# Two-layer trunk: attention with feed-forward, then gated recurrence with mixture of experts

A Trainium2 kernel in Tile, and a series of changes to it. Each change is traced through the code, then its result is given.

The kernel carries 256 tokens, as two blocks of 128 partitions, through two layers; the second has eight experts of seven steps each, 56 steps in all, and the expert loop makes one more pass to finish the last. `Stream` loads weights ahead of use into `raw` tiles, `slab` pairs, or lent or extra tiles, and splits most pieces into a float32r high and low part in the four-slot tags `whi` and `wlo`. `mm3` sums three products of these parts in PSUM, on banks of the tags `acc`, `mm` and `tr`. `ws.room` bounds how many loaded, unsplit entries may sit in `raw` tiles and `slab` pairs, so that the 17 `slab` slots also serve `x3s`, `ple` and `late_experts`. The framework derives the semaphores from each tile's readers and writers, and `tc.issue_after` adds scheduling edges.

## The inputs

The reference program's inputs, by name, type and shape:

~~~text
x: float32 [1, 256, 1024]
p: float32 [2, 1, 256, 256]
ln_mix_g: float32 [2, 1024]
ln_mix_b: float32 [2, 1024]
ln_ffn_g: float32 [2, 1024]
ln_ffn_b: float32 [2, 1024]
ple_w: float32 [2, 256, 1024]
ple_gate_w: float32 [2, 1024, 1024]
fox_w_in: float32 [1, 1024, 3088]
fox_b_f: float32 [1, 16]
fox_w_out: float32 [1, 1024, 1024]
lru_w_in: float32 [1, 1024, 2560]
lru_conv_w: float32 [1, 4, 1280]
lru_conv_b: float32 [1, 1280]
lru_w_a: float32 [1, 10, 128, 128]
lru_b_a: float32 [1, 1280]
lru_w_x: float32 [1, 10, 128, 128]
lru_b_x: float32 [1, 1280]
lru_lambda: float32 [1, 1280]
lru_w_out: float32 [1, 1280, 1024]
cv_w_in: float32 [0, 1024, 2048]
cv_b_in: float32 [0, 2048]
cv_dw_w: float32 [0, 31, 1024]
cv_dw_b: float32 [0, 1024]
cv_ln_g: float32 [0, 1024]
cv_ln_b: float32 [0, 1024]
cv_w_out: float32 [0, 1024, 1024]
cv_b_out: float32 [0, 1024]
gdn_w_in: float32 [0, 1024, 4112]
gdn_conv_w: float32 [0, 4, 3072]
gdn_a_log: float32 [0, 8]
gdn_dt_bias: float32 [0, 8]
gdn_norm_g: float32 [0, 128]
gdn_w_out: float32 [0, 1024, 1024]
ffn_w_gu: float32 [1, 1024, 5632]
ffn_w_down: float32 [1, 2816, 1024]
moe_w_router: float32 [1, 1024, 8]
moe_b_router: float32 [1, 8]
moe_w_gu: float32 [1, 8, 1024, 7168]
moe_w_down: float32 [1, 8, 3584, 1024]
~~~

## The kernel

This version passes the check below. Parts that the changes do not touch are left out, as marked.

~~~python
from contextlib import ExitStack
import concourse.bass as bass
import concourse.tile as tile
from concourse import mybir
from concourse._compat import with_exitstack
F32 = mybir.dt.float32
F32R = mybir.dt.float32r
BF16 = mybir.dt.bfloat16
I32 = mybir.dt.int32
U32 = mybir.dt.uint32
AF = mybir.ActivationFunctionType
ALU = mybir.AluOpType
AX = mybir.AxisListType
PSUM = bass.MemoryType.PSUM
P = 128
S = 256
NT = S // P
D = 1024
KD = D // P
ALPHA = 4 ** 0.25
LN_EPS = 1e-5
HEADS = 16
DH = 64
D_FF = 2816
PLE = 256
LRU_W = 1280
LRU_B = LRU_W // P
N_EXP = 8
D_EXP = 3584
NG = D_EXP // 512
CAP = 128
NEG = -1.0e30
N_RAW = 8
N_PIECE = 4
N_SLAB = 17
LATE_STEP = 26
class Stream:
    def __init__(self, nc, pool, slab):
        self.nc, self.pool, self.slab = nc, pool, slab
        self.todo, self.raws, self.parts = [], [], []
        self.used = 0
        self.limit = None
        self.lent, self.extra = {}, {}
        self.n_raw, self.n_slab, self.where = N_RAW, 0, []
    def add(self, src, lo=None, loads=1, split=True):
        self.todo.append((src, lo or (self.nc.vector,) * 2, loads, split))
    def room(self, n_raw, n_slab):
        self.n_raw, self.n_slab = n_raw, n_slab
        self.ahead()
    def lend(self, i, alloc):
        self.lent[i] = alloc
    def _load_one(self, where="raw"):
        i = len(self.raws)
        if i in self.lent:
            where = "lent"
        src, _, loads, _ = self.todo[i]
        m, n = src.shape[1:]
        half = m // 2
        alloc = self.lent[i] if where == "lent" else self.extra.get(where)
        tile_ = alloc() if alloc else None
        if where == "slab":
            halves, loads = [self.slab([P, half, n]) for _ in range(2)], 2
        elif isinstance(tile_, list):
            halves, loads = [t.rearrange("p (m n) -> p m n", m=half) for t in tile_], 2
        else:
            if tile_ is None:
                tile_ = self.pool.tile([P, 2048], F32, tag="raw", name=f"raw{i}", bufs=N_RAW)
            whole = tile_.rearrange("p (m n) -> p m n", m=m)
            halves = [whole[:, q * half:(q + 1) * half, :] for q in range(2)]
        if loads == 1:
            self.nc.sync.dma_start(whole, src)
        else:
            for q in range(2):
                self.nc.sync.dma_start(halves[q], src[:, q * half:(q + 1) * half, :])
        self.where.append(where)
        self.raws.append(halves)
    def split_into(self, alloc, n):
        for _ in range(n):
            while len(self.raws) * 2 <= len(self.parts):
                self._load_one()
            self._split_one(alloc)
    def _split_one(self, alloc=None):
        nc, n = self.nc, len(self.parts)
        i, q = divmod(n, 2)
        src, lo_engine, _, split = self.todo[i]
        if not split:
            self.parts.append(None)
            return
        half = src.shape[1] // 2
        shape = [P, half, src.shape[2]]
        if alloc is None:
            hi = self.pool.tile(shape, F32R, tag="whi", name=f"whi{n}", bufs=N_PIECE)
            lo = self.pool.tile(shape, F32R, tag="wlo", name=f"wlo{n}", bufs=N_PIECE)
        else:
            hi, lo = alloc(shape, F32R), alloc(shape, F32R)
        piece = self.raws[i][q]
        nc.scalar.copy(hi, piece)
        lo_engine[q].tensor_sub(lo, piece, hi.bitcast(F32))
        self.parts.append((hi, lo))
        if q:
            self.raws[i] = None
    def ahead(self):
        n = len(self.todo)
        while len(self.raws) < n:
            waiting = self.where[self.used + N_PIECE // 2:]
            free = [w for w in self.extra if w not in waiting]
            if len(self.raws) in self.lent:
                self._load_one()
            elif free:
                self._load_one(free[0])
            elif waiting.count("raw") < self.n_raw:
                self._load_one()
            elif waiting.count("slab") < self.n_slab:
                self._load_one("slab")
            else:
                break
        upto = min(2 * n, 2 * self.used + max(N_PIECE, 2))
        if self.limit is not None:
            upto = min(upto, max(self.limit, 2 * self.used + 2))
        while len(self.parts) < upto:
            self._split_one()
    def take_raw(self):
        self.ahead()
        halves, self.raws[self.used] = self.raws[self.used], None
        self.used += 1
        return halves
    def take(self):
        self.ahead()
        i = 2 * self.used
        halves = self.parts[i], self.parts[i + 1]
        self.parts[i] = self.parts[i + 1] = None
        half = self.todo[self.used][0].shape[1] // 2
        self.used += 1
        def w(k):
            hi, lo = halves[k // half]
            return hi[:, k % half, :], lo[:, k % half, :]
        return w
@with_exitstack
def hybrid_trunk_kernel(ctx: ExitStack, tc: tile.TileContext, x, p, ln_mix_g, ln_mix_b, ln_ffn_g, ln_ffn_b,
# ... lines 140 to 143 left out
    V, A, T, G = nc.vector, nc.scalar, nc.tensor, nc.gpsimd
    consts = ctx.enter_context(tc.tile_pool(name="consts", bufs=1))
    keep = ctx.enter_context(tc.tile_pool(name="keep", bufs=1))
    wpool = ctx.enter_context(tc.tile_pool(name="wpool", bufs=1))
    ps = ctx.enter_context(tc.tile_pool(name="ps", bufs=1, space=PSUM))
    act = ctx.enter_context(tc.tile_pool(name="act", bufs=1))
    uid = [0]
    def nm(s):
        uid[0] += 1
        return f"{s}_{uid[0]}"
    def bank(tag):
        return ps.tile([P, 512], F32, tag=tag, name=nm(tag), bufs={"acc": 4, "mm": 2, "tr": 2}[tag])
    def slab(shape, dt=F32):
        return act.tile(shape, dt, tag="slab", name=nm("slab"), bufs=N_SLAB)
    def x_tile():
        return keep.tile([P, D], F32, tag="x", name=nm("x"), bufs=NT)
    def aux(shape, dt=F32, tag="aux"):
        return keep.tile(shape, dt, tag=tag, name=nm(tag), bufs=1)
    def z_tile(i, shape=(P, D), dt=F32):
        return keep.tile(list(shape), dt, tag=f"z{i}", name=nm("z"), bufs=1)
    HALF = [slice(0, 512), slice(512, 1024)]
    TOK = [slice(0, P), slice(P, 2 * P)]
    ws = Stream(nc, wpool, slab)
    def cols(w, c, n=256):
        return w[:, c:c + n].rearrange("(k p) n -> p k n", p=P)
    def rows(w, r):
        return w[r:r + 2 * P, :].rearrange("(k p) n -> p k n", p=P)
    def moe_cols(e, up, j, h):
        c = up * D_EXP + 512 * j
        return moe_w_gu[0, e][512 * h:512 * (h + 1), c:c + 512].rearrange("(k p) n -> p k n", p=P)
    def add_ple(i):
        ws.add(rows(ple_w[i], 0), split=False)
    def add_gate(i):
        for c in range(4):
            ws.add(cols(ple_gate_w[i], 256 * c), None if c > 1 else (G, G))
    for g in range(2):
        for part in range(3):
            for c in range(2):
                ws.add(cols(fox_w_in[0], part * D + g * 512 + c * 256), loads=1 if g + part + c else 2)
    for c in range(4):
        ws.add(rows(fox_w_out[0], 256 * c))
    add_ple(0)
    NJ = D_FF // 256
    for j in range(NJ):
        ws.add(cols(ffn_w_gu[0], 256 * j), None if j else (G, G))
        ws.add(cols(ffn_w_gu[0], D_FF + 256 * j))
        if 0 < j < NJ - 1:
            ws.add(rows(ffn_w_down[0], 256 * (j - 1)))
    for j in (NJ - 2, NJ - 1):
        ws.add(rows(ffn_w_down[0], 256 * j))
    add_gate(0)
    for j in range(5):
        ws.add(cols(lru_w_in[0], LRU_W + 256 * j))
    for j in range(5):
        ws.add(cols(lru_w_in[0], 256 * j))
    for j in range(5):
        ws.add(rows(lru_w_out[0], 256 * j), None if j else (G, G))
    LAST = N_EXP * NG
    def add_gu(s, up, halves=(0, 1)):
        if s < LAST:
            for h in halves:
                ws.add(moe_cols(s // NG, up, s % NG, h), (G, G) if s + up == 0 else (V, V if up + h else G))
    def add_down(s):
        if s:
            e, j = divmod(s - 1, NG)
            ws.add(rows(moe_w_down[0, e], 512 * j))
            ws.add(rows(moe_w_down[0, e], 512 * j + 256), loads=2 if s == LAST else 1)
    add_ple(1)
    FIRST_MOE = len(ws.todo)
    for s in range(LAST + 1):
        add_gu(s, 0)
        add_gu(s, 1, (0, 1) if s == LAST - 1 else (0,))
        add_down(s)
        if s != LAST - 1:
# ... lines 218 to 220 left out
    for tb in range(NT):
        t = x_tile()
        for n in range(2):
            nc.sync.dma_start(t[:, HALF[n]], x[0, TOK[tb], HALF[n]])
        xcur.append(t)
    scratch = aux([P, 2, D])
# ... lines 227 to 230 left out
    bf = consts.tile([HEADS, 1], F32, name="bf")
# ... lines 232 to 234 left out
    ident_r = consts.tile([P, P], F32R, name="ident_r")
    V.tensor_scalar(ident_r, diff_i, 0.0, None, op0=ALU.is_equal)
    ident = ident_r.bitcast(F32)
    ident_b = consts.tile([P, P], BF16, name="ident_b")
# ... lines 239 to 243 left out
    before = consts.tile([P, P], BF16, name="before")
    V.tensor_scalar(before, diff_i, 0.0, None, op0=ALU.is_gt)
    ones_b = consts.tile([P, P], BF16, name="ones_b")
# ... lines 247 to 251 left out
    slots = consts.tile([P, N_EXP], F32, name="slots")
    V.tensor_copy(slots, slot_i[:, 0:N_EXP])
    slots1 = consts.tile([P, P], F32, name="slots1")
    V.tensor_scalar_add(slots1, slot_i, 1.0)
    nhalf = consts.tile([P, 1], F32, name="nhalf")
    G.memset(nhalf, -0.5)
    def splits_after(*ins):
        with ExitStack() as st:
            for i in ins:
                st.enter_context(tc.issue_after(i.ins))
            ws.limit = None
            ws.ahead()
    def transposed(get, tb, dst):
        b = bank("tr")
        for k in range(4):
            T.transpose(b[:, k * P:(k + 1) * P], get(k), ident)
        bv = b.rearrange("p (k t) -> p k t", k=4)
        hi, lo = dst
        return (A.copy(hi[:, :, TOK[tb]], bv),
                V.tensor_sub(lo[:, :, TOK[tb]], bv, hi[:, :, TOK[tb]].bitcast(F32)))
    def new_xT():
        return [(slab([P, 4, S], F32R), slab([P, 4, S], F32R)) for _ in range(2)]
    def x_transpose(xt, tb, dst, half=None):
        for h in range(2) if half is None else (half,):
            ins = transposed(lambda k: xt[:, h * 512 + k * P:h * 512 + (k + 1) * P], tb, dst[h])
        return ins
    def mm3(o, lh, ll, rh, rl, first, last):
        T.matmul(o, lh, rh, start=first, stop=False)
        T.matmul(o, lh, rl, start=False, stop=False)
        return T.matmul(o, ll, rh, start=False, stop=last)
    def tok_cols(o, xT, w, tb, k0=0, nk=KD, first=True, last=True):
        for k in range(nk):
            xh, xl = xT[(k0 + k) // 4]
            kk = (k0 + k) % 4
            mm3(o, xh[:, kk, TOK[tb]], xl[:, kk, TOK[tb]], *w(k), first and k == 0, last and k == nk - 1)
    def feat_cols(o, xT, w, c, k0=0, nk=KD, first=True, last=True):
        sl = slice(c * P, (c + 1) * P)
        for k in range(k0, k0 + nk):
            xh, xl = xT[k // 4]
            hi, lo = w(k)
            ins = mm3(o, hi[:, sl], lo[:, sl], xh[:, k % 4, :], xl[:, k % 4, :],
                      first and k == k0, last and k == k0 + nk - 1)
        return ins
    def row_chunks(accs, parts, tb, first, last, by_half=False):
        n_p = len(parts)
        order = [(q, n) for q in range(n_p) for n in range(2)]
        for q, n in sorted(order, key=lambda t: t[1]) if by_half else order:
            yh, yl, w = parts[q]
            for k in range(2):
                hi, lo = w(k)
                mm3(accs[n], yh[:, k, TOK[tb]], yl[:, k, TOK[tb]], hi[:, HALF[n]], lo[:, HALF[n]],
                    first and q == 0 and k == 0, last and q == n_p - 1 and k == 1)
    ln_gb = {}
    def load_ln(key, g, b, tiles=None):
        if tiles is None:
            t = aux([P, 2, D])
            tiles = t[:, 0, :], t[:, 1, :]
        for t, v in zip(tiles, (g, b)):
            nc.sync.dma_start(t, v.rearrange("(o d) -> o d", o=1).broadcast_to([P, D]))
        ln_gb[key] = tiles
    def norm_stats(t, n, st):
        V.bn_stats(st[:, n, :], t[:, HALF[n]])
    def norm_apply(t, st, key):
        g, b = ln_gb[key]
        mv = keep.tile([P, 2], F32, tag="lnmv", name=nm("lnmv"), bufs=2)
        V.bn_aggr(mv, st)
        rstd = keep.tile([P, 1], F32, tag="lnrs", name=nm("lnrs"), bufs=2)
        G.tensor_scalar_add(rstd, mv[:, 1:2], LN_EPS)
        ins = G.tensor_tensor(rstd, rstd, nhalf, op=ALU.pow)
        for ns in HALF:
            V.scalar_tensor_tensor(t[:, ns], t[:, ns], mv[:, 0:1], g[:, ns], op0=ALU.subtract, op1=ALU.mult)
        for ns in HALF:
            last = V.scalar_tensor_tensor(t[:, ns], t[:, ns], rstd, b[:, ns], op0=ALU.mult, op1=ALU.add)
        return ins, last
    def new_stats():
        return keep.tile([P, 2, 6], F32, tag="lnst", name=nm("lnst"), bufs=2)
    def residual_norm(accs, xt, key):
        t, st = xt, new_stats()
        for n in range(2):
            V.scalar_tensor_tensor(t[:, HALF[n]], t[:, HALF[n]], ALPHA, accs[n], op0=ALU.mult, op1=ALU.add)
            norm_stats(t, n, st)
        return t, norm_apply(t, st, key)[0]
    def p_load(i, t):
        for tb in range(NT):
            nc.sync.dma_start(t[:, tb * PLE:(tb + 1) * PLE], p[i, 0, TOK[tb], :])
        return t
    def p_transpose(pt, t):
        ts = [pt[:, tb * PLE:(tb + 1) * PLE] for tb in range(NT)]
        b = bank("tr")
        for tb in range(NT):
            for k in range(2):
                T.transpose(b[:, k * S + tb * P:k * S + (tb + 1) * P], ts[tb][:, k * P:(k + 1) * P], ident)
        t = t.rearrange("p (k t) -> p k t", k=2)
        A.copy(t, b.rearrange("p (k t) -> p k t", k=2))
        return t
    def ple_proj(pT, new):
        w = ws.take_raw()
        r = []
        for tb in range(NT):
            r.append(new())
            for n in range(2):
                b = bank("mm")
                for k in range(2):
                    ins = T.matmul(b, pT[:, k, TOK[tb]], w[k][:, 0, HALF[n]], start=k == 0, stop=k == 1)
                A.copy(r[tb][:, HALF[n]], b)
                yield r, ins
    def ple_gate(xs, xT, ple, new_sg, done, short_end=False):
        for n in range(2):
            w0, w1 = ws.take(), ws.take()
# ... lines 361 to 402 left out
    ap = att.enter_context(tc.tile_pool(name="att", bufs=1))
    def log_forget():
        fz_ps = bank("tr")
        fzv = fz_ps[:, 0:NT * HEADS].rearrange("p (t h) -> p t h", t=NT)
        for tb in range(NT):
            T.transpose(fzv[:, tb, :], fzT[:, TOK[tb]], ident[:HEADS, :HEADS])
        w = NT * HEADS
        fz, logf, *tmp = (scratch[:, 6 * P + w * i:6 * P + w * (i + 1)].rearrange("p (t h) -> p t h", t=NT)
                          for i in range(7))
        V.tensor_copy(fz, fzv)
        l1 = log1p_exp_neg(fz, tmp)
        V.scalar_tensor_tensor(logf, fz, 0.0, l1, op0=ALU.min, op1=ALU.subtract)
        return logf
    def cumulate(logf):
        cb = bank("tr")
        T.matmul(cb[:HEADS, 0:S], logf[:, 0, :], triu_ones, start=True, stop=False)
        T.matmul(cb[:HEADS, P:S], logf[:, 1, :], triu_ones[:, 0:P], start=False, stop=True)
        V.tensor_copy(cT, cb[:HEADS, 0:S])
        A.mul(ncT, cb[:HEADS, 0:S], -1.0)
# ... lines 422 to 465 left out
    def attend(g, qkv):
# ... lines 467 to 470 left out
        def scores(i):
            tb, h0, hp = groups[i]
            kw = (tb + 1) * P
            if h0 == 0:
                nmx[tb] = ap.tile([P, 8], F32, tag="nmx", name=nm("nmx"), bufs=2)
                ssum[tb] = ap.tile([P, 8], F32, tag="ssum", name=nm("ssum"), bufs=2)
# ... lines 477 to 484 left out
            pr[i] = ap.tile([P, hp, kw], F32, tag="pr", name=nm("pr"), bufs=3)
# ... lines 486 to 489 left out
        def transposes(i):
            nonlocal pz
            tb, h0, hp = groups[i]
            nk = tb + 1
            pb = bank("tr")
            pv = pb.rearrange("p (h k q) -> p h k q", h=hp, k=nk)
            for h in range(hp):
                for k in range(nk):
                    T.transpose(pv[:, h, k, :], pr[i][:, h, k * P:(k + 1) * P], ident)
            pz = z_tile(i // 2 % 2) if i % 2 == 0 else pz
            prT[i] = pz[:, i % 2 * 512:(i % 2 + 1) * 512].rearrange("p (h k q) -> p h k q", h=hp, k=nk)
            V.tensor_copy(prT[i], pv)
        def sums(i):
# ... lines 503 to 511 left out
            if h0 + hp == 8:
                rs = ap.tile([P, 8], F32, tag="rs", name=nm("rs"), bufs=2)
# ... lines 514 to 526 left out
    def weave(main, others):
        for _ in main:
            next(others, None)
# ... lines 530 to 543 left out
    ch = consts.tile([P, 80], F32, name="ch")
# ... lines 545 to 547 left out
    sp8 = consts.tile([P, LRU_B], F32, name="sp8")
# ... lines 549 to 554 left out
    def half_parts(yT, c, w):
        hi, lo = yT[c // 2]
        k = 2 * (c % 2)
        return hi[:, k:k + 2, :], lo[:, k:k + 2, :], w
    def accumulators():
        return [[bank("acc") for _ in range(2)] for _ in range(NT)]
# ... lines 561 to 596 left out
    wr_raw = consts.tile([P, KD, N_EXP], F32, name="wr_raw")
    nc.sync.dma_start(wr_raw, moe_w_router[0].rearrange("(k p) n -> p k n", p=P))
    br = consts.tile([N_EXP, 1], F32, name="br")
# ... lines 600 to 608 left out
    fp = ff.enter_context(tc.tile_pool(name="ff", bufs=1))
    accs = accumulators()
    sy = aux([P, 4, 2, S], tag="y")
    h_set = [z_tile(i, (P, 2, 2, S), F32R) for i in range(2)] + [fp.tile([P, 2, 2, S], F32R, name="h_set")]
# ... lines 613 to 666 left out
    lp = lru.enter_context(tc.tile_pool(name="lru", bufs=1))
    p1 = lp.tile([P, D], F32, name="p1")
    pT = p_transpose(p_load(1, p1[:, 0:512]), p1[:, 512:])
    GRP = [range(0, 4), range(4, 8), range(8, 10)]
    def blocks():
        t = [slab([P, 4, S]) for _ in range(3)]
        return t, [t[c // 4][:, c % 4, :] for c in range(LRU_B)]
# ... lines 674 to 677 left out
    def scans(q):
        n = len(GRP[q])
        V.tensor_mul(it[q][:, 0:n, :], it[q][:, 0:n, :], rt[q][:, 0:n, :])
        for c in GRP[q]:
            V.tensor_tensor_scan(rs_[c], us[c], is_[c], 0.0, op0=ALU.mult, op1=ALU.add)
    def gates(c):
        b = bank("tr")
        T.matmul(b[:, 0:S], wax[c // 4][:, 0, c % 4, :], us[c], start=True, stop=True)
        T.matmul(b[:, S:2 * S], wax[c // 4][:, 1, c % 4, :], us[c], start=True, stop=True)
        A.activation(rs_[c], b[:, 0:S], AF.Sigmoid, bias=ch[:, 50 + c:51 + c])
        sig.append(A.activation(is_[c], b[:, S:2 * S], AF.Sigmoid, bias=ch[:, 60 + c:61 + c]))
        G.tensor_mul(is_[c], is_[c], us[c])
        V.tensor_scalar_mul(rs_[c], rs_[c], sp8[:, c:c + 1])
# ... lines 691 to 713 left out
    for j, tag in enumerate(("acc", "mm", "mm", "tr", "tr")):
# ... lines 715 to 722 left out
        if j in (1, 2):
            with tc.issue_after(sig[-1].ins):
                for q, grp in ((0, GRP[0]),) if j == 1 else ((1, GRP[1]), (2, GRP[2])):
                    n = len(grp)
                    u, m = ut[q][:, 0:n, :], rt[q][:, 0:n, :]
                    A.activation(u, m, AF.Exp)
                    sq = slab([P, 4, S])
                    sig.append(A.activation(sq[:, 0:n, :], m, AF.Tanh, scale=-1.0))
                    G.tensor_mul(m, u, u)
                    V.scalar_tensor_tensor(m, m, 1.0, sq[:, 0:n, :], op0=ALU.add, op1=ALU.mult)
        if j == 3:
            with tc.issue_after(sig[-1].ins):
                for q, grp in enumerate(GRP):
                    n = len(grp)
                    m = rt[q][:, 0:n, :]
                    sq_i = A.activation(m, m, AF.Sqrt)
            scans(0)
    ws.room(N_RAW - 2, 3)
    accs = accumulators()
    parts = []
    yy = aux([P, 2, 2, 2, S], F32R, tag="y")
    ges = lp.tile([P, 2, 2, S], F32, tag="x3T", name="ges", bufs=1)
    for j in range(5):
        yh, yl = yy[:, j % 2, 0, :, :], yy[:, j % 2, 1, :, :]
        ge = ges[:, j % 2, :, :]
        gv = gate_ps[j].rearrange("p (t s) -> p t s", t=2)
        with tc.issue_after(sq_i.ins):
            A.activation(ge, gv, AF.Gelu_apprx_tanh)
        for t in range(2):
            V.tensor_mul(ge[:, t, :], ge[:, t, :], rs_[2 * j + t])
        A.copy(yh, ge)
        V.tensor_sub(yl, ge, yh.bitcast(F32))
        if j < 2:
            scans(j + 1)
        if j == 2:
            ws.room(N_RAW - 2, 5)
        if j == 3:
            ws.limit = 2 * ws.used + 5
        parts.append((yh, yl, ws.take()))
        if j < 3:
            for tb in range(NT):
                row_chunks(accs[tb], parts, tb, j == 0, False)
            parts = []
    def persist(shape, dt, name):
        return consts.tile(shape, dt, name=name)
# ... lines 768 to 771 left out
    cnt = persist([1, N_EXP + 1], I32, "cnt")
    x3 = []
    def route_logits(tb):
        x3T = lp.tile([P, KD, P], F32, tag="x3T", name=nm("x3T"), bufs=1)
        for h in range(2):
            b = bank("tr")
            for k in range(4):
                t_i = T.transpose(b[:, k * P:(k + 1) * P], x3[tb][:, h * 512 + k * P:h * 512 + (k + 1) * P], ident)
            bv = b.rearrange("p (k t) -> p k t", k=4)
            evac.append((V.tensor_copy if h else A.copy)(x3T[:, 4 * h:4 * h + 4, :], bv))
        lgT_ps = bank("tr")
        for k in range(KD):
            T.matmul(lgT_ps[0:N_EXP, 0:P], wr_raw[:, k, :], x3T[:, k, :], start=k == 0, stop=k == KD - 1)
        lgT = p1[0:N_EXP, tb * P:(tb + 1) * P]
        V.tensor_scalar(lgT, lgT_ps[0:N_EXP, 0:P], br, None, op0=ALU.add)
        lg_ps = bank("tr")
        return lg_ps, t_i, T.transpose(lg_ps[:, 0:N_EXP], lgT, ident[0:N_EXP, 0:N_EXP])
    def route(tb, lg_ps):
        def small(s, w=N_EXP, dt=F32):
            return consts.tile([P, w], dt, tag=s, name=nm(s), bufs=2)
        lg = small("lg")
        V.tensor_copy(lg, lg_ps[:, 0:N_EXP])
        mx, ix, ixf = small("mx"), small("ix", dt=U32), small("ixf")
        V.max(mx, lg)
        V.max_index(ix, mx, lg)
        V.tensor_copy(ixf, ix)
        s1, s2 = small("s1"), small("s2")
        V.tensor_scalar(s2, slots[:, 0:N_EXP], ixf[:, 1:2], None, op0=ALU.is_equal)
        V.scalar_tensor_tensor(sel[:, tb, :], slots[:, 0:N_EXP], ixf[:, 0:1], s2, op0=ALU.is_equal, op1=ALU.add)
        V.tensor_scalar(s1, slots[:, 0:N_EXP], ixf[:, 0:1], None, op0=ALU.is_equal)
        V.tensor_add(self32[:, tb, :], s1, s2)
        o = pos_ps[:, tb * N_EXP:(tb + 1) * N_EXP]
        if tb:
            T.matmul(o, ones_b, sel[:, 0, :], start=True, stop=False)
        T.matmul(o, before, sel[:, tb, :], start=tb == 0, stop=True)
        V.scalar_tensor_tensor(posm[:, tb, :], o, 1.0, self32[:, tb, :], op0=ALU.add, op1=ALU.mult)
        def weights():
            w1, w2 = small("w1", 1), small("w2", 1)
            V.tensor_sub(w2, mx[:, 1:2], mx[:, 0:1])
            A.activation(w2, w2, AF.Exp)
            V.tensor_scalar_add(w1, w2, 1.0)
            V.reciprocal(w1, w1)
            V.tensor_mul(w2, w2, w1)
            V.tensor_scalar_mul(s1, s1, w1)
            V.scalar_tensor_tensor(wt[:, tb, :], s2, w2, s1, op0=ALU.mult, op1=ALU.add)
        return weights
    def split_x3(tb):
        t = [slab([P, D], F32R) for _ in range(2)]
        A.copy(t[0], x3[tb])
        (V if tb else G).tensor_sub(t[1], x3[tb], t[0].bitcast(F32))
        return t
    pos_ps = bank("mm")
    wts, lgs, evac, x3s = [], [], [], []
    for tb in range(NT):
        row_chunks(accs[tb], parts, tb, False, True, tb == 1)
        t, ins = residual_norm(accs[tb], x2[tb], "mix1")
        x3.append(t)
        if tb:
            splits_after(ins)
            steps = ple_proj(pT, lambda: slab([P, D]))
            for _ in range(3):
                ple, last = next(steps)
            with tc.issue_after(last.ins):
                lgs.append(route_logits(1))
            with tc.issue_after(lgs[1][1].ins):
                wts.append(route(0, lgs[0][0]))
            with tc.issue_after(lgs[1][2].ins):
                next(steps)
            wts.append(route(1, lgs[1][0]))
        else:
            lgs.append(route_logits(0))
            x3s.append(split_x3(0))
    lru.close()
    mp = ctx.enter_context(tc.tile_pool(name="moe", bufs=1))
    more = {tag: lambda tag=tag: aux([P, 2048], tag=tag) for tag in ("y", "aux")}
    ws.extra = more
    ws.room(N_RAW - 2, 5)
    with ExitStack() as st:
        for i in evac[2:]:
            st.enter_context(tc.issue_after(i.ins))
        x3s.append(split_x3(1))
    def one_hots():
        t = mp.tile([P, NT, 2 * CAP], F32R, tag="sl", name=nm("oh"), bufs=2)
        return [t[:, tb, :] for tb in range(NT)]
    def gather(e0):
        oh = one_hots()
        for tb, t in enumerate(oh):
            for e in range(2):
                V.tensor_scalar(t[:, e * CAP:(e + 1) * CAP], slots1, posm[:, tb, e0 + e:e0 + e + 1], None,
                                op0=ALU.is_equal)
        xe = [wpool.tile([P, 2, KD, CAP], F32R, tag="raw", name=nm("xe"), bufs=N_RAW) for _ in range(2)]
        for d in range(KD):
            b = bank(("tr", "acc")[d % 2])
            for part in range(2):
                for tb in range(NT):
                    T.matmul(b[:, part * S:(part + 1) * S], x3s[tb][part][:, d * P:(d + 1) * P], oh[tb],
                             start=tb == 0, stop=tb == NT - 1)
            src = b.rearrange("p (l e s) -> p l e s", l=2, e=2)
            A.copy(xe[0][:, :, d, :], src[:, :, 0, :])
            (A.copy if e0 else V.tensor_copy)(xe[1][:, :, d, :], src[:, :, 1, :])
        ohT = []
        for e in range(2):
            b = bank("tr")
            br = b.bitcast(F32R)
            for tb in range(NT):
                T.transpose(br[:, TOK[tb]], oh[tb][:, e * CAP:(e + 1) * CAP], ident_r)
            t = mp.tile([P, S], F32R, tag="ohT", name=nm("ohT"), bufs=4)
            ins = A.copy(t, b[:, 0:S])
            ohT.append(t)
        return xe, ohT, ins
    def moe_gu_half(o, xe, k0):
        w = ws.take()
        for k in range(4):
            mm3(o, xe[:, 0, k0 + k, :], xe[:, 1, k0 + k, :], *w(k), k0 + k == 0, k0 + k == KD - 1)
    def moe_up(ub, xe, sl):
        moe_gu_half(ub, xe, 4)
        V.tensor_mul(sl, sl, ub)
        return sl
    def moe_h_transpose(h, last=False):
        b = bank("tr")
        for k in range(4):
            T.transpose(b[:, k * P:(k + 1) * P], h[:, k * P:(k + 1) * P], ident)
        t = aux([P, 2, 4, P], F32R, tag="y") if last else z_tile(0, (P, 2, 4, P), F32R)
        hT, hTl = t[:, 0, :, :], t[:, 1, :, :]
        bv = b.rearrange("p (k t) -> p k t", k=4)
        A.copy(hT, bv)
        V.tensor_sub(hTl, bv, hT.bitcast(F32))
        return hT, hTl
    def moe_down(y, hT, hTl, j):
        ch_ = [ws.take()]
        for c in range(2):
            for k in range(2):
                hi, lo = ch_[c](k)
                for n in range(2):
                    mm3(y[n], hT[:, 2 * c + k, :], hTl[:, 2 * c + k, :], hi[:, HALF[n]], lo[:, HALF[n]],
                        j == 0 and c == 0 and k == 0, j == NG - 1 and c == 1 and k == 1)
            if c == 0:
                ch_.append(ws.take())
    def moe_split(y):
        r = []
        yy = aux([P, 2, 2, 512], F32R, tag="y")
        for n in range(2):
            yh, yl = yy[:, n, 0, :], yy[:, n, 1, :]
            A.copy(yh, y[n])
            V.tensor_sub(yl, y[n], yh.bitcast(F32))
            r.append((yh, yl))
        return r
    def moe_combine(e, tb, ohT, ys):
        for n, (yh, yl) in enumerate(ys):
            b = bank("acc")
            T.matmul(b, ohT[:, TOK[tb]], yh, start=True, stop=False)
            T.matmul(b, ohT[:, TOK[tb]], yl, start=False, stop=True)
            V.scalar_tensor_tensor(acc[tb][:, HALF[n]], b, wt[:, tb, e:e + 1], acc[tb][:, HALF[n]],
                                   op0=ALU.mult, op1=ALU.add)
    def late_expert(lt, big, e):
        xe, y, w0, w1, h, hT, oh = big
        for tb in range(NT):
            pz = lt.tile([P, 1], F32, tag="pz", name=nm("pz"), bufs=2)
            V.tensor_scalar_add(pz, posm[:, tb, e:e + 1], -float(CAP))
            V.tensor_scalar(oh[tb], slots1, pz, None, op0=ALU.is_equal)
        for d in range(KD):
            b = bank("mm")
            for part in range(2):
                for tb in range(NT):
                    T.matmul(b[:, 0:CAP], x3s[tb][part][:, d * P:(d + 1) * P], oh[tb],
                             start=part == 0 and tb == 0, stop=part == 1 and tb == NT - 1)
            V.tensor_copy(xe[:, d * CAP:(d + 1) * CAP], b[:, 0:CAP])
        V.memset(y, 0.0)
        for j in range(NG):
            gu = []
            for up in range(2):
                b = bank("mm")
                for k in range(KD):
                    w = (w0, w1)[k % 2]
                    nc.sync.dma_start(w, moe_cols(e, up, j, k // 4)[:, k % 4, :])
                    T.matmul(b, xe[:, k * CAP:(k + 1) * CAP], w, start=k == 0, stop=k == KD - 1)
                gu.append(b)
            A.activation(h, gu[0], AF.Silu)
            V.tensor_mul(h, h, gu[1])
            b = bank("mm")
            for k in range(4):
                T.transpose(b[:, k * P:(k + 1) * P], h[:, k * P:(k + 1) * P], ident)
            V.tensor_copy(hT, b)
            for k in range(4):
                for n, w in enumerate((w0, w1)):
                    nc.sync.dma_start(w, moe_w_down[0, e][(4 * j + k) * P:(4 * j + k + 1) * P, HALF[n]])
                    b = bank("mm")
                    T.matmul(b, hT[:, k * P:(k + 1) * P], w, start=True, stop=True)
                    V.tensor_add(y[:, HALF[n]], y[:, HALF[n]], b)
        for tb in range(NT):
            b = bank("mm")
            T.transpose(b[:, 0:P], oh[tb].bitcast(F32), ident)
            V.tensor_copy(hT[:, 0:P], b[:, 0:P])
            for n in range(2):
                b = bank("mm")
                T.matmul(b, hT[:, 0:P], y[:, HALF[n]], start=True, stop=True)
                V.scalar_tensor_tensor(acc[tb][:, HALF[n]], b, wt[:, tb, e:e + 1], acc[tb][:, HALF[n]],
                                       op0=ALU.mult, op1=ALU.add)
    def value(c):
        return nc.values_load(cnt[0:1, c:c + 1], min_val=0, max_val=S,
                              skip_runtime_bounds_check_because="an expert gets at most all tokens")
    def late_experts():
        big = [slab([P, D]) for _ in range(2)]
        ty = aux([P, 4, 512], tag="y")
        big += [ty[:, i, :] for i in range(4)]
        big.append([t[:, 0:CAP] for t in one_hots()])
        with tc.tile_pool(name="late", bufs=1) as lt:
            with tc.If(value(N_EXP) > CAP):
                for e in range(N_EXP):
                    with tc.If(value(e) > CAP):
                        late_expert(lt, big, e)
    pairs = {0: gather(0)}
    ws.room(N_RAW - 2, 7)
    for w in wts:
        with tc.issue_after(pairs[0][2].ins):
            w()
    cnt_ps = pos_ps[0:1, 32:32 + N_EXP]
    for tb in range(NT):
        T.matmul(cnt_ps, ones_b[:, 0:1], sel[:, tb, :], start=tb == 0, stop=tb == NT - 1)
    V.tensor_copy(cnt[:, 0:N_EXP], cnt_ps)
    V.tensor_reduce(cnt[:, N_EXP:N_EXP + 1], cnt_ps, axis=AX.X, op=ALU.max)
    h = hT = y = None
    for s in range(LAST + 1):
        e, j = divmod(s, NG)
        pe, pj = divmod(s - 1, NG)
        if s == LATE_STEP:
            late_experts()
        if s == LAST - 1:
            load_ln("ffn1", ln_ffn_g[1], ln_ffn_b[1], [slab([P, D]) for _ in range(2)])
        if pj == 0:
            y = [bank("acc") for _ in range(2)]
        if s == NG - 1:
            at = aux([P, NT, D])
            acc = [at[:, tb, :] for tb in range(NT)]
            for tb in range(NT):
                A.mul(acc[tb], x3[tb], ALPHA)
        if s == 1:
            more["z"] = lambda: [z_tile(1), slab([P, D])]
        if s == 3:
            del more["aux"]
        if s == 4:
            del more["y"]
        if s == NG:
            ws.room(N_RAW - 2, 6)
        if s == NG + 2:
            ws.room(N_RAW - 2, 5)
        if s == 2 * NG - 3:
            ws.room(N_RAW - 3, 5)
        if s == LATE_STEP - 8:
            ws.room(N_RAW - 3, 3)
        if s == 2 * NG - 2:
            x3s = [split_x3(tb) for tb in range(NT)]
        if s == 2 * NG + 1:
            more["x"] = lambda: [x_tile() for _ in range(2)]
        if s < LAST:
            xe = pairs[e // 2][0][e % 2]
            gb = bank("mm")
            moe_gu_half(gb, xe, 0)
            moe_gu_half(gb, xe, 4)
        if s:
            hT = moe_h_transpose(h, s == LAST)
        if s < LAST:
            sl = mp.tile([P, 512], F32, tag="sl", name=nm("sl"), bufs=2)
            A.activation(sl, gb, AF.Silu)
            ub = bank("mm")
            moe_gu_half(ub, xe, 0)
        if s == LAST - 1:
            h_next = moe_up(ub, xe, sl)
        if s + 1 < LAST and (s + 1) % (2 * NG) == 0:
            pairs[e // 2 + 1] = gather(e + 1)
        if s:
            moe_down(y, *hT, pj)
        if s and pj == NG - 1:
            ys = moe_split(y)
        if s < LAST:
            h = h_next if s == LAST - 1 else moe_up(ub, xe, sl)
        if s < LAST and s and pj == NG - 1:
            for tb in range(NT):
                moe_combine(pe, tb, pairs[pe // 2][1][pe % 2], ys)
    xT = new_xT()
    for tb in range(NT):
        moe_combine(pe, tb, pairs[pe // 2][1][pe % 2], ys)
        st = new_stats()
        with tc.issue_after(last.ins) if tb else ExitStack():
            for n in range(2):
                norm_stats(acc[tb], n, st)
        ins, last = norm_apply(acc[tb], st, "ffn1")
        if tb == 0:
            splits_after(ins)
        x_transpose(acc[tb], tb, xT)
    def store(tb, c0, c1):
        nc.sync.dma_start(out[0, TOK[tb], c0:c1], acc[tb][:, c0:c1])
    ple_gate(acc, xT, ple, lambda: mp.tile([P, 512], F32, tag="sl", name=nm("sg"), bufs=2), store, True)
_INS = ["x", "p", "ln_mix_g", "ln_mix_b", "ln_ffn_g", "ln_ffn_b", "ple_w", "ple_gate_w", "fox_w_in", "fox_b_f",
        "fox_w_out", "lru_w_in", "lru_conv_w", "lru_conv_b", "lru_w_a", "lru_b_a", "lru_w_x", "lru_b_x",
        "lru_lambda", "lru_w_out", "ffn_w_gu", "ffn_w_down", "moe_w_router", "moe_b_router", "moe_w_gu",
        "moe_w_down"]
_OUTS = [((1, S, D), "float32")]
def kernel(**inputs):
    import numpy as _np
    import concourse.bacc as _bacc
    import concourse.tile as _tile
    from concourse import mybir as _mybir
    from concourse.bass_utils import run_bass_kernel_spmd as _run
    nc = _bacc.Bacc("TRN2", target_bir_lowering=False, num_devices=1)
    arrays, args = {}, []
    for name in _INS:
        a = _np.ascontiguousarray(inputs[name])
        arrays[f"in_{name}_dram"] = a
        args.append(nc.dram_tensor(f"in_{name}_dram", a.shape, _mybir.dt.from_np(a.dtype), kind="ExternalInput").ap())
    for i, (shape, dtype) in enumerate(_OUTS):
        dt = _mybir.dt.from_np(_np.dtype(dtype))
        args.append(nc.dram_tensor(f"out_{i}_dram", shape, dt, kind="ExternalOutput").ap())
    with _tile.TileContext(nc) as tc:
        hybrid_trunk_kernel(tc, *args)
    r = _run(nc, [arrays], core_ids=[0])
# ... lines 1088 to 1090 left out
~~~

## The check

Each version is built for the chip and then run in the instruction-level simulator with its race detector on. The run must end, and the outputs must be finite and agree with the reference within bounds. A version can fail by a data race (a PSUM bank conflict among them), a semaphore race, a deadlock, NaN or inf, wrong values, a read of memory that it has not written, or a refusal by the build. The simulator fills memory that was never written with NaN and refuses most reads of bytes that still belong to an earlier tile. Tile gives a tile its slot at its first write; tiles of one tag take their slots in the order in which the code first writes them, while other ready work may be reordered; a deadlock over slots is found when the kernel is built.

## Change 1, to the kernel above

~~~diff
--- before.py
+++ after.py
@@ -815,13 +815,8 @@
             V.tensor_scalar_mul(s1, s1, w1)
             V.scalar_tensor_tensor(wt[:, tb, :], s2, w2, s1, op0=ALU.mult, op1=ALU.add)
         return weights
-    def split_x3(tb):
-        t = [slab([P, D], F32R) for _ in range(2)]
-        A.copy(t[0], x3[tb])
-        (V if tb else G).tensor_sub(t[1], x3[tb], t[0].bitcast(F32))
-        return t
     pos_ps = bank("mm")
-    wts, lgs, evac, x3s = [], [], [], []
+    wts, lgs, evac = [], [], []
     for tb in range(NT):
         row_chunks(accs[tb], parts, tb, False, True, tb == 1)
         t, ins = residual_norm(accs[tb], x2[tb], "mix1")
@@ -840,16 +835,23 @@
             wts.append(route(1, lgs[1][0]))
         else:
             lgs.append(route_logits(0))
-            x3s.append(split_x3(0))
     lru.close()
     mp = ctx.enter_context(tc.tile_pool(name="moe", bufs=1))
     more = {tag: lambda tag=tag: aux([P, 2048], tag=tag) for tag in ("y", "aux")}
     ws.extra = more
     ws.room(N_RAW - 2, 5)
-    with ExitStack() as st:
-        for i in evac[2:]:
-            st.enter_context(tc.issue_after(i.ins))
-        x3s.append(split_x3(1))
+    def split_x3(after=()):
+        r = []
+        for tb in range(NT):
+            t = [slab([P, D], F32R) for _ in range(2)]
+            with ExitStack() as st:
+                for i in after if tb else ():
+                    st.enter_context(tc.issue_after(i.ins))
+                A.copy(t[0], x3[tb])
+                (V if tb else G).tensor_sub(t[1], x3[tb], t[0].bitcast(F32))
+            r.append(t)
+        return r
+    x3s = split_x3(evac[2:])
     def one_hots():
         t = mp.tile([P, NT, 2 * CAP], F32R, tag="sl", name=nm("oh"), bufs=2)
         return [t[:, tb, :] for tb in range(NT)]
@@ -1020,7 +1022,7 @@
         if s == LATE_STEP - 8:
             ws.room(N_RAW - 3, 3)
         if s == 2 * NG - 2:
-            x3s = [split_x3(tb) for tb in range(NT)]
+            x3s = split_x3()
         if s == 2 * NG + 1:
             more["x"] = lambda: [x_tile() for _ in range(2)]
         if s < LAST:
~~~

The change rewrites `split_x3` to split both token blocks in one call, and moves the first block's split to after `ws.room(N_RAW - 2, 5)`. Two things are to be checked: whether each `slab` tile, first written in the new order, gets a slot without waiting on work behind it, and whether `x3[0]` is unchanged between `route_logits(0)` and its split.

When `x3s = split_x3(evac[2:])` is reached, `ws.room(N_RAW - 2, 5)` limits the stream to 5 unsplit `slab` entries, 10 slots. `ws.ahead` has already emitted the splits of every entry outside that window. `ple` holds 2, and the recurrence's blocks had their last reads in the earlier loop over `j`. The four tiles of the split make 16 of 17. The edges from `evac[2:]`, used only when `tb` is 1, point at the two copies of `route_logits(1)`, which stand in front. The later `ws.room(N_RAW - 2, 7)` asks for more slots, and these come from `x3s` after `gather(0)`, again in front. No tile waits on work behind it.

`x3[0]` is the tile that `residual_norm` returned for block 0. Between `route_logits(0)` and the split, `residual_norm(accs[1], x2[1], "mix1")` writes `x2[1]`, `route_logits(1)` reads `x3[1]`, `route` reads its logits, `ple_proj` fills new slabs, and the stream loads into `raw`, `y` and `aux`. None writes `x3[0]`. `A.copy` and `G.tensor_sub` then split the same values into `slab` tiles, and `gather(0)` follows.

Verdict: it passes the check.

Result: the version passed the check.

## Change 2, on top of change 1

~~~diff
--- before.py
+++ after.py
@@ -43,7 +43,7 @@
         self.lent, self.extra = {}, {}
         self.n_raw, self.n_slab, self.where = N_RAW, 0, []
     def add(self, src, lo=None, loads=1, split=True):
-        self.todo.append((src, lo or (self.nc.vector,) * 2, loads, split))
+        self.todo.append((src, lo or self.nc.vector, loads, split))
     def room(self, n_raw, n_slab):
         self.n_raw, self.n_slab = n_raw, n_slab
         self.ahead()
@@ -95,7 +95,7 @@
             hi, lo = alloc(shape, F32R), alloc(shape, F32R)
         piece = self.raws[i][q]
         nc.scalar.copy(hi, piece)
-        lo_engine[q].tensor_sub(lo, piece, hi.bitcast(F32))
+        lo_engine.tensor_sub(lo, piece, hi.bitcast(F32))
         self.parts.append((hi, lo))
         if q:
             self.raws[i] = None
@@ -175,7 +175,7 @@
         ws.add(rows(ple_w[i], 0), split=False)
     def add_gate(i):
         for c in range(4):
-            ws.add(cols(ple_gate_w[i], 256 * c), None if c > 1 else (G, G))
+            ws.add(cols(ple_gate_w[i], 256 * c), None if c > 1 else G)
     for g in range(2):
         for part in range(3):
             for c in range(2):
@@ -185,7 +185,7 @@
     add_ple(0)
     NJ = D_FF // 256
     for j in range(NJ):
-        ws.add(cols(ffn_w_gu[0], 256 * j), None if j else (G, G))
+        ws.add(cols(ffn_w_gu[0], 256 * j), None if j else G)
         ws.add(cols(ffn_w_gu[0], D_FF + 256 * j))
         if 0 < j < NJ - 1:
             ws.add(rows(ffn_w_down[0], 256 * (j - 1)))
@@ -197,12 +197,12 @@
     for j in range(5):
         ws.add(cols(lru_w_in[0], 256 * j))
     for j in range(5):
-        ws.add(rows(lru_w_out[0], 256 * j), None if j else (G, G))
+        ws.add(rows(lru_w_out[0], 256 * j), None if j else G)
     LAST = N_EXP * NG
     def add_gu(s, up, halves=(0, 1)):
         if s < LAST:
             for h in halves:
-                ws.add(moe_cols(s // NG, up, s % NG, h), (G, G) if s + up == 0 else (V, V if up + h else G))
+                ws.add(moe_cols(s // NG, up, s % NG, h), None if s + up else G)
     def add_down(s):
         if s:
             e, j = divmod(s - 1, NG)
@@ -321,8 +321,8 @@
         for ns in HALF:
             V.scalar_tensor_tensor(t[:, ns], t[:, ns], mv[:, 0:1], g[:, ns], op0=ALU.subtract, op1=ALU.mult)
         for ns in HALF:
-            last = V.scalar_tensor_tensor(t[:, ns], t[:, ns], rstd, b[:, ns], op0=ALU.mult, op1=ALU.add)
-        return ins, last
+            V.scalar_tensor_tensor(t[:, ns], t[:, ns], rstd, b[:, ns], op0=ALU.mult, op1=ALU.add)
+        return ins
     def new_stats():
         return keep.tile([P, 2, 6], F32, tag="lnst", name=nm("lnst"), bufs=2)
     def residual_norm(accs, xt, key):
@@ -330,7 +330,7 @@
         for n in range(2):
             V.scalar_tensor_tensor(t[:, HALF[n]], t[:, HALF[n]], ALPHA, accs[n], op0=ALU.mult, op1=ALU.add)
             norm_stats(t, n, st)
-        return t, norm_apply(t, st, key)[0]
+        return t, norm_apply(t, st, key)
     def p_load(i, t):
         for tb in range(NT):
             nc.sync.dma_start(t[:, tb * PLE:(tb + 1) * PLE], p[i, 0, TOK[tb], :])
@@ -1023,7 +1023,6 @@
             ws.room(N_RAW - 3, 3)
         if s == 2 * NG - 2:
             x3s = split_x3()
-        if s == 2 * NG + 1:
             more["x"] = lambda: [x_tile() for _ in range(2)]
         if s < LAST:
             xe = pairs[e // 2][0][e % 2]
@@ -1054,10 +1053,9 @@
     for tb in range(NT):
         moe_combine(pe, tb, pairs[pe // 2][1][pe % 2], ys)
         st = new_stats()
-        with tc.issue_after(last.ins) if tb else ExitStack():
-            for n in range(2):
-                norm_stats(acc[tb], n, st)
-        ins, last = norm_apply(acc[tb], st, "ffn1")
+        for n in range(2):
+            norm_stats(acc[tb], n, st)
+        ins = norm_apply(acc[tb], st, "ffn1")
         if tb == 0:
             splits_after(ins)
         x_transpose(acc[tb], tb, xT)
~~~

The change gives each `Stream` entry one `lo` engine, drops the `issue_after` around the last `norm_stats`, and sets `more["x"]` right after the second `split_x3`. Two things are to be checked: whether every read of `x3` precedes the reuse of the `x` slots without a circular wait, and whether every `lo` entry and `norm_apply` caller matches the single-value form.

`x_tile` has two slots, and `more["x"]` asks for two tiles. `x3[tb]` is read by `route_logits`, the first `split_x3`, `A.mul` at step 6 and the second `split_x3` at step 12. Both parts of `x3s` are `slab` tiles, so no later `gather` touches `x3`. The lambda is stored after `x3s = split_x3()` and called by the next `ahead`, so its DMAs wait only for work in front of them.

The last of those reads, the second split, needs four `slab` slots. `n_slab` is 5 from step 9, where 122 entries are taken; at most 14 entries were waiting then, up to entry 136. Before step 12 the window starts at entry 141, so the stream holds at most 10 slots, `z` one and `ple` two. With four more that is 17 of 17, and there is no circle.

`add` stores `lo or self.nc.vector`; its callers pass `None`, `G` or nothing, and `_split_one` calls `lo_engine.tensor_sub`. `norm_apply` returns `ins`, which `residual_norm` passes on and the last loop hands to `splits_after(ins)`. `norm_stats` still follows the `moe_combine` writes of `acc[tb]` through their data dependence.

Verdict: it passes the check.

Result: the version passed the check.

## Change 3, on top of change 2

~~~diff
--- before.py
+++ after.py
@@ -843,7 +843,7 @@
     def split_x3(after=()):
         r = []
         for tb in range(NT):
-            t = [slab([P, D], F32R) for _ in range(2)]
+            t = slab([P, D], F32R), x3[tb].bitcast(F32R)
             with ExitStack() as st:
                 for i in after if tb else ():
                     st.enter_context(tc.issue_after(i.ins))
@@ -921,8 +921,8 @@
     def moe_combine(e, tb, ohT, ys):
         for n, (yh, yl) in enumerate(ys):
             b = bank("acc")
-            T.matmul(b, ohT[:, TOK[tb]], yh, start=True, stop=False)
-            T.matmul(b, ohT[:, TOK[tb]], yl, start=False, stop=True)
+            T.matmul(b, ohT[:, TOK[tb]], yl, start=True, stop=False)
+            T.matmul(b, ohT[:, TOK[tb]], yh, start=False, stop=True)
             V.scalar_tensor_tensor(acc[tb][:, HALF[n]], b, wt[:, tb, e:e + 1], acc[tb][:, HALF[n]],
                                    op0=ALU.mult, op1=ALU.add)
     def late_expert(lt, big, e):
@@ -1013,10 +1013,6 @@
             del more["aux"]
         if s == 4:
             del more["y"]
-        if s == NG:
-            ws.room(N_RAW - 2, 6)
-        if s == NG + 2:
-            ws.room(N_RAW - 2, 5)
         if s == 2 * NG - 3:
             ws.room(N_RAW - 3, 5)
         if s == LATE_STEP - 8:
~~~

The change stores the low part of `x3s` in `x3` itself, makes `moe_combine` multiply `yl` before `yh`, and removes two `ws.room` calls. Two things are to be checked: whether `x3[tb]` holds the full input when `A.mul(acc[tb], x3[tb], ALPHA)` and the second `split_x3` read it, and whether `more["x"]` can obtain `x` slots without waiting on later `gather` calls.

`t = slab([P, D], F32R), x3[tb].bitcast(F32R)` makes the `tensor_sub` into `t[1]` write the remainder over `x3[tb]`. No line between the split and step 6 adds the high part back, so `A.mul(acc[tb], x3[tb], ALPHA)` and the second `split_x3` read only a remainder. That is a fault in the values, but the build meets another one first.

`x3s[tb][1]` is now `x3[tb]` itself, so both slots of tag `x` stay held until the last reads, in `late_experts` at step 26 and `gather(4)` and `gather(6)` at steps 27 and 41. In step 12, with 140 entries taken and 11 to 14 waiting, `ahead` gives `more["x"]` an entry from 152 to 156. Step 14 takes that entry.

Its load waits for an `x` slot, so its `whi` pieces stay unwritten, and tag order holds back every later `whi`. Step 15 gets no weights, so its `h` never exists and step 16's `moe_h_transpose` never writes its `tr` bank. `gather(4)` needs `tr` banks behind that one, so it never comes to read `x3`. The `x` slots are never released, and the circle is closed.

Verdict: it deadlocks.

Result: the version deadlocked.

~~~text
DeadlockException: Deadlock detected!
Tile x_463_6717 (needed by I-6719, InstDMACopy from kernel.py::74) is waiting for a slot of tag 'x' of pool 'keep' (bufs=2); all of that tag's slots are held by x_1_70, x_2_73.
Tile raw166_7120 (needed by I-7121, InstDMACopy from kernel.py::71) is waiting for a slot of tag 'raw' of pool 'wpool' (bufs=8); all of that tag's slots are held by raw153_6721, raw154_6743, raw157_6824, raw158_6846, raw163_7050, raw165_7098, xe_485_6958, xe_486_6959.
[cut]
~~~
